# A change to a kernel

A Trainium2 kernel in raw Bass. Each change is traced through the code before it is run; then its result is given, and at the end why.

## The inputs

From the reference program:

~~~python
D_MODEL = 1024
BATCH = 1
SEQ = 512
DEPTH = 2
N_MIXERS = 2
CONV_WIDTH = 31
N_HEADS = 16
N_KV_HEADS = 2
HEAD_DIM = 64
GROUP = N_HEADS // N_KV_HEADS
WINDOW = 128
BLOCK = WINDOW
QKV_DIM = (N_HEADS + 2 * N_KV_HEADS) * HEAD_DIM
ATTN_DIM = N_HEADS * HEAD_DIM
D_FF = 4 * D_MODEL
REL_BUCKETS = 32
REL_MAX_DIST = 128
NORM_EPS = 1e-6
N_CONV_LAYERS = (DEPTH + 1) // 2
N_ATTN_LAYERS = DEPTH // 2
NEG_INF = -1e30
kernel_name = "hybrid_conformer_conv_swa_sink_trunk"
_drawn_inputs = setup_inputs
def setup_inputs(seed: int = 0) -> dict:
    key = jax.random.key(seed)
    ks = iter(jax.random.split(key, 32))
    f32 = jnp.float32
    def nrm(shape, scale):
        return jax.random.normal(next(ks), shape, f32) * scale
    NC, NA = N_CONV_LAYERS, N_ATTN_LAYERS
    return {
        "x": nrm((BATCH, SEQ, D_MODEL), 1.0),
        "conv_norm_g": 1.0 + nrm((NC, D_MODEL), 0.02),
        "conv_w_in": nrm((NC, D_MODEL, 2 * D_MODEL), D_MODEL ** -0.5),
        "conv_b_in": nrm((NC, 2 * D_MODEL), 0.02),
        "conv_dw": nrm((NC, CONV_WIDTH, D_MODEL), CONV_WIDTH ** -0.5),
        "conv_dw_b": nrm((NC, D_MODEL), 0.02),
        "conv_ln_g": 1.0 + nrm((NC, D_MODEL), 0.02),
        "conv_ln_b": nrm((NC, D_MODEL), 0.02),
        "conv_w_out": nrm((NC, D_MODEL, D_MODEL), D_MODEL ** -0.5),
        "conv_b_out": nrm((NC, D_MODEL), 0.02),
        "attn_norm_g": 1.0 + nrm((NA, D_MODEL), 0.02),
        "w_qkv": nrm((NA, D_MODEL, QKV_DIM), D_MODEL ** -0.5),
        "b_qkv": nrm((NA, QKV_DIM), 0.02),
        "q_norm_g": 1.0 + nrm((NA, HEAD_DIM), 0.02),
        "k_norm_g": 1.0 + nrm((NA, HEAD_DIM), 0.02),
        "sinks": nrm((NA, N_HEADS), 0.5),
        "w_o": nrm((NA, ATTN_DIM, D_MODEL), ATTN_DIM ** -0.5),
        "b_o": nrm((NA, D_MODEL), 0.02),
        "rel_bias": nrm((REL_BUCKETS, N_HEADS), 0.5),
        "mlp_norm_g": 1.0 + nrm((DEPTH, D_MODEL), 0.02),
        "w_up": nrm((DEPTH, D_MODEL, D_FF), D_MODEL ** -0.5),
        "w_down": nrm((DEPTH, D_FF, D_MODEL), D_FF ** -0.5),
    }
def setup_inputs(seed=0):
    import zlib
    import numpy as np
    out = dict(_drawn_inputs(seed))
    spreads = {}
    factors = {'conv_norm_g': 4.096,
     'conv_b_in': 4.003,
     'conv_ln_g': 3.842,
     'conv_ln_b': 4.53,
     'conv_b_out': 2.7,
     'attn_norm_g': 8.0,
     'b_qkv': 4.722,
     'q_norm_g': 8.0,
     'k_norm_g': 8.0,
     'sinks': 64.0,
     'b_o': 24.765}
    for name, (base, spread) in spreads.items():
        noise = np.random.default_rng([zlib.crc32(name.encode()), seed]).standard_normal(out[name].shape)
        drawn = base * np.exp(spread * noise) if base else spread * noise
        out[name] = __import__('jax').numpy.asarray(drawn.astype(out[name].dtype))
    for name, factor in factors.items():
        out[name] = (out[name] * factor).astype(out[name].dtype)
    return out
~~~

## The kernel

This version passes the check below. Parts that the changes do not touch are left out, as marked.

~~~python
from contextlib import ExitStack
import numpy as np
import concourse.bass as bass
from concourse import mybir
ALU = mybir.AluOpType
ACT = mybir.ActivationFunctionType
AX = mybir.AxisListType
F32 = mybir.dt.float32
F32R = mybir.dt.float32r
P = 128
D = 1024
T = 512
KT = D // P
TAPS = 31
PAD = TAPS - 1
HEADS = 16
HD = 64
BLOCKS = T // P
FF = 4 * D
HALF_TILES = FF // P // 2
EPS = 1e-6
NEG = -1e30
REL_BUCKETS = 32
# ... lines 24 to 26 left out
C_OUT = C_IN + 2 * D // CHUNK
C_MLP0 = C_OUT + D // CHUNK
MLP_CHUNKS = FF // CHUNK + FF // D * D // CHUNK
C_KV = C_MLP0 + MLP_CHUNKS
C_Q = C_KV + 1
C_O = C_Q + D // CHUNK
C_MLP1 = C_O + D // CHUNK
CHUNKS = C_MLP1 + MLP_CHUNKS
_cols = dict(conv_g=KT, b_in=2 * KT, dw=TAPS * KT, dw_b=KT, ln_g=KT, ln_b=KT, b_out=KT, attn_g=KT,
             b_qkv=KT + 2, q_g=1, k_g=1, b_o=KT, mlp_g=2 * KT)
COL = {}
_at = 0
for _name, _n in _cols.items():
    COL[_name] = _at
    _at += _n
N_PAR = _at
N_CONST = P + P + P + 2
RV = 3 * P
# ... lines 45 to 52 stand in the diff
        base = [(nc.sbuf_base + 63) // 64 * 64]
        def at(name, shape, dt, offset):
            assert offset + 4 * int(np.prod(shape[1:])) <= nc.sbuf_usable_end, name
            names[name] = (nc.alloc_sbuf_tensor_at(name, shape, dt, offset=offset), offset)
            return names[name][0]
        def sb(name, shape, dt=F32):
            offset = base[0]
            base[0] += (4 * int(np.prod(shape[1:])) + 31) // 32 * 32
            return at(name, shape, dt, offset)
        def sem(name):
            return ctx.enter_context(nc.semaphore(name))
        X = sb("residual", [P, KT, T])
        AH = sb("act_hi", [P, KT, T], F32R)
        AL = sb("act_lo", [P, KT, T], F32R)
        RAW = [sb(f"w_raw{s}", [P, KT, CHUNK]) for s in range(2)]
        WH = [sb(f"w_hi{s}", [P, KT, CHUNK], F32R) for s in range(2)]
        WL = [sb(f"w_lo{s}", [P, KT, CHUNK], F32R) for s in range(2)]
        PAR = sb("params", [P, N_PAR])
        CON = sb("consts", [P, N_CONST])
        ONES, IDENT, HEAD_ONES = CON[:, 0:P], CON[:, P:2 * P], CON[:, 2 * P:3 * P]
        HEAD_COLS = CON[:, 3 * P:3 * P + 2]
        SQ = sb("squares", [P, 2, T])
        SS = sb("square_sum", [P, T])
        Z = sb("mean_square", [P, T])
        R2 = sb("rstd_squared", [P, T])
        R = sb("rstd", [P, T])
        TM = sb("scaled", [P, 2, T])
        RB = sb("relu", [P, 2, T])
        VB = sb("relu_squared", [P, 2, T])
        BIAS = sb("bias", [P, HEADS, 2 * P])
        SINK = sb("sinks", [P, HEADS])
        GB = sb("q_gain_bias", [P, KT])
        region = base[0]
        HH = sb("hidden_hi", [P, HALF_TILES, T], F32R)
# ... lines 87 to 93 stand in the diff
        RL = sb("ln_rstd", [P, T])
# ... lines 95 to 103 stand in the diff
        KSH = sb("k_stack_hi", [P, 2, T], F32R)
        KSL = sb("k_stack_lo", [P, 2, T], F32R)
        VH = sb("v_hi", [P, BLOCKS, P], F32R)
        VL = sb("v_lo", [P, BLOCKS, P], F32R)
        QST = [sb(f"q_stack{s}", [P, 2, T], F32R) for s in range(2)]
        PH = [sb(f"probs_hi{s}", [P, 2, 2, P], F32R) for s in range(2)]
        LG = sb("logits", [P, RING, 2, 2 * P + 8])
        assert base[0] <= region_end
        base[0] = region_end
        PL = [at(f"probs_lo{s}", [P, 2, 2, P], F32R, names["relu_squared"][1] + 4 * T * s) for s in range(2)]
        NM = sb("neg_max", [P, RING, 2])
        RS = sb("prob_sum", [P, RING, 2])
        RI = sb("prob_scale", [P, RING, 2])
        RQ = sb("q_scale", [P, 2, 2 * BLOCKS])
        QZ = sb("q_square_sum", [P, 4, 2 * BLOCKS])
        assert base[0] <= nc.sbuf_usable_end
        prep = names["relu_squared"][1]
        OHOT = at("onehot", [REL_BUCKETS, P], F32, prep)
        RELB = at("rel_bias_in", [REL_BUCKETS, HEADS], F32, prep + 4 * P)
        RVT = at("bias_rows", [HEADS, RV], F32, prep + 4 * (P + HEADS))
        PS = [ctx.enter_context(nc.psum_tensor(f"bank{b}", [P, T], F32)) for b in range(8)]
# ... lines 125 to 129 left out
        tile_mm = sem("tile_mm")
        a_hi = sem("a_hi")
        a_lo = sem("a_lo")
        sq_done = sem("sq_done")
        ss_acc = sem("ss_acc")
        stat_mm = sem("stat_mm")
        r2_done = sem("r2_done")
        r_done = sem("r_done")
        dve_step = sem("dve_step")
# ... lines 139 to 144 stand in the diff
        yn_done, silu_done, z_hi, z_lo = sem("yn_done"), sem("silu_done"), sem("z_hi"), sem("z_lo")
        x_done = sem("x_done")
        tm_done = sem("tm_done")
        relu_done = sem("relu_done")
        hh_done, v_done, h_lo = sem("hh_done"), sem("v_done"), sem("h_lo")
        bias_mm, rows_done, rows_out, bias_in = (sem("bias_mm"), sem("rows_done"),
                                                 sem("rows_out"), sem("bias_in"))
        kv_scaled, k_biased, v_biased = (sem("kv_scaled"), sem("k_biased"),
# ... lines 153 to 168 left out
        def par(name, i=0):
            return PAR[:, COL[name] + i:COL[name] + i + 1]
        def bias_of(head, lo):
            first = BIAS[:, head, 2 * P - 1 - lo:2 * P - lo]
            return bass.AP(first.tensor, first.offset, [first.ap[0], [-1, 2 * P - lo]])
        def parx(name, i):
            return PAR[:, bass.ds(COL[name] + i, 1)]
# ... lines 176 to 179 left out
        def _(sp):
# ... lines 181 to 188 left out
            with sp.Fori(1, CHUNKS // 2) as i:
                for s in range(2):
                    sp.wait_ge(w_split, 2 * i + s - 1)
                    sp.dma_start(RAW[s][:], w_all[bass.ds(2 * i + s, 1)].rearrange("a p k n -> (a p) k n")).then_inc(w_landed[s], 16)
# ... lines 193 to 198 left out
        def hi_of_chunk(act, c, s, landed, first=False):
            act.wait_ge(w_landed[s], 16 * landed)
            if not first:
                act.wait_ge(tile_mm, 2 * (c - 1))
            act.activation(WH[s][:], RAW[s][:], ACT.Copy).then_inc(w_hi_done, 1)
        def lo_of_chunk_part(eng, c, s, part, parts):
            ks = slice(part * KT // parts, (part + 1) * KT // parts)
            eng.wait_ge(w_hi_done, c + 1)
            ins = eng.tensor_tensor(out=WL[s][:, ks, :], in0=RAW[s][:, ks, :], in1=WH[s][:, ks, :].bitcast(F32),
                                    op=ALU.subtract)
            if part == parts - 1:
                ins.then_inc(w_split, 1)
        def lo_of_chunk(eng, c, s, handover=False):
            if handover:
                eng.wait_ge(w_split, c)
            eng.wait_ge(w_hi_done, c + 1)
            eng.tensor_tensor(out=WL[s][:], in0=RAW[s][:], in1=WH[s][:].bitcast(F32),
                              op=ALU.subtract).then_inc(w_split, 1)
        def make_operand_act(act, rnd, k, j, gain):
            act.wait_ge(ss_acc, (KT + 1) * rnd + k)
            act.activation(AH[:, k, :], X[:, k, :], ACT.Identity, scale=gain).then_inc(a_hi, 1)
            act.activation(SQ[:, j, :], X[:, k, :], ACT.Square).then_inc(sq_done, 1)
        def make_operand_dve(dve, rnd, k, gain):
            dve.wait_ge(a_hi, KT * rnd + k + 1)
            dve.scalar_tensor_tensor(out=AL[:, k, :], in0=X[:, k, :], scalar=gain,
                                     in1=AH[:, k, :].bitcast(F32), op0=ALU.mult,
                                     op1=ALU.subtract).then_inc(a_lo, 1)
        def clear_sum(pool, rnd):
            if rnd:
                pool.wait_ge(stat_mm, rnd)
            pool.memset(SS[:], 0.0).then_inc(ss_acc, 1)
        def add_square(pool, rnd, k, j):
            pool.wait_ge(sq_done, KT * rnd + k + 1)
            pool.wait_ge(ss_acc, (KT + 1) * rnd + k + 1)
            pool.tensor_tensor(out=SS[:], in0=SS[:], in1=SQ[:, j, :], op=ALU.add).then_inc(ss_acc, 1)
        def product(pe, bank, s, j, k, bh, bl, start, stop):
            wh, wl = WH[s][:, k, j * P:(j + 1) * P], WL[s][:, k, j * P:(j + 1) * P]
            pe.matmul(bank, wh, bh, start=start, stop=False)
            pe.matmul(bank, wh, bl, start=False, stop=False)
            return pe.matmul(bank, wl, bh, start=False, stop=stop)
        def chunk_by_k(pe, banks, s, bh, bl, wait_k):
            for k in range(KT):
                wait_k(k)
                for j in range(2):
                    mm = product(pe, banks[j][:], s, j, k, bh[:, k, :], bl[:, k, :], k == 0, k == KT - 1)
                    if k == KT - 1:
# ... lines 245 to 254 stand in the diff
            steps[s.name] = steps.get(s.name, 0) + 1
            instr.then_inc(s, 1)
            eng.wait_ge(s, steps[s.name])
        def project_pe(pe, c0, xb, bh, bl, ready, count):
            with pe.Fori(0, 2) as i:
                for s in range(2):
                    buf = (c0 + s) % 2
                    pe.wait_ge(w_split, c0 + 2 * i + s + 1)
# ... lines 263 to 266 left out
                    for j in range(2):
                        pe.wait_ge(x_done, xb + 4 * i + 2 * s + j + 1)
                        for k in range(KT):
                            mm = product(pe, PS[2 * s + j][:], buf, j, k, bh[:, k, :], bl[:, k, :],
                                         k == 0, k == KT - 1)
                        mm.then_inc(tile_mm, 1)
        def project_act(act, c0, xb, rnd, gain):
            with act.Fori(0, 2) as i:
                for s in range(2):
                    hi_of_chunk(act, c0 + 2 * i + s + 1, (c0 + s + 1) % 2, (c0 + s + 1) // 2 + i + 1)
                    for j in range(2):
                        k = 4 * i + 2 * s + j
                        act.wait_ge(x_done, BANK_CREDIT + xb + k + 1)
                        make_operand_act(act, rnd, k, j, parx(*gain(k)))
        def project_dve(dve, c0, xb, rnd, bias, gain):
            with dve.Fori(0, 2) as i:
                for s in range(2):
                    for j in range(2):
                        k = 4 * i + 2 * s + j
                        dve.wait_ge(tile_mm, 2 * c0 + k + 1)
                        dve.scalar_tensor_tensor(out=X[:, k, :], in0=PS[2 * s + j][:], scalar=parx(bias, k),
                                                 in1=X[:, k, :], op0=ALU.add, op1=ALU.add).then_inc(x_done, 1)
                        make_operand_dve(dve, rnd, k, parx(*gain(k)))
        def project_pool(pool, c0, xb, rnd):
            clear_sum(pool, rnd)
            with pool.Fori(0, 2) as i:
                for s in range(2):
                    lo_of_chunk(pool, c0 + 2 * i + s + 1, (c0 + s + 1) % 2)
                    for j in range(2):
                        add_square(pool, rnd, 4 * i + 2 * s + j, j)
        def mlp_pe(pe, l, c0, xb, rnd):
            for half in range(2):
                h0 = (2 * l + half) * HALF_TILES
                c = c0 + half * MLP_CHUNKS // 2
                with pe.Fori(0, 4) as i:
                    for s in range(2):
                        pe.wait_ge(w_split, c + 2 * i + s + 1)
                        if s == 0:
                            pe.wait_ge(relu_done, h0 + 4 * i + 2)
                            chunk_by_k(pe, PS[0:2], c0 % 2, AH, AL,
                                       lambda k: pe.wait_ge(a_lo, KT * rnd + k + 1))
                            continue
                        for j in range(2):
                            pe.wait_ge(relu_done, h0 + 4 * i + 2 * s + j + 1)
                            for k in range(KT):
                                mm = product(pe, PS[2 * s + j][:], (c0 + s) % 2, j, k, AH[:, k, :],
                                             AL[:, k, :], k == 0, k == KT - 1)
                            mm.then_inc(tile_mm, 1)
# ... lines 315 to 317 left out
                with pe.Fori(0, 4) as i:
                    for s in range(2):
                        pe.wait_ge(w_split, c + 2 * i + s + 1)
                        for j in range(2):
                            if s == 0:
                                pe.wait_ge(x_done, BANK_CREDIT + xb + half * KT + 2 * i + j - 1)
                            for k in range(KT):
                                if j == 0:
                                    pe.wait_ge(h_lo, h0 + KT * s + k + 1)
                                mm = product(pe, PS[4 + j][:], (c0 + s) % 2, j, k, HH[:, KT * s + k, :],
                                             HL[:, KT * s + k, :], s == 0 and k == 0, s == 1 and k == KT - 1)
                            mm.then_inc(tile_mm, 1)
        def mlp_act(act, l, c0, xb, nxt):
            for half in range(2):
                h0 = (2 * l + half) * HALF_TILES
                c = c0 + half * MLP_CHUNKS // 2
                with act.Fori(0, 4) as i:
                    for s in range(2):
                        hi_of_chunk(act, c + 2 * i + s + 1, (c0 + s + 1) % 2, (c + s + 1) // 2 + i + 1)
                        for j in range(2):
                            h = 4 * i + 2 * s + j
                            act.wait_ge(tile_mm, 2 * c + h + 1)
                            act.wait_ge(v_done, h0 + h + 1)
                            act.activation(RB[:, j, :], PS[2 * s + j][:], ACT.Relu).then_inc(relu_done, 1)
                            act.wait_ge(relu_done, BANK_CREDIT + h0 + h + 1)
                            act.activation(HH[:, h, :], RB[:, j, :], ACT.Square).then_inc(hh_done, 1)
                c += KT
                def down(i, last=False):
                    for s in range(2):
                        if not (last and s == 1):
                            hi_of_chunk(act, c + 2 * i + s + 1, (c0 + s + 1) % 2, (c + s + 1) // 2 + i + 1)
                    if half == 1 and nxt is not None:
                        for j in range(2):
                            act.wait_ge(x_done, BANK_CREDIT + xb + KT + 2 * i + j + 1)
                            make_operand_act(act, nxt[0], 2 * i + j, j, parx(nxt[1], 2 * i + j))
                if half == 1 and nxt is None:
                    with act.Fori(0, 3) as i:
                        down(i)
                    down(3, last=True)
                else:
                    with act.Fori(0, 4) as i:
                        down(i)
        def mlp_dve(dve, l, c0, xb, rnd, nxt):
            for half in range(2):
                h0 = (2 * l + half) * HALF_TILES
                c = c0 + half * MLP_CHUNKS // 2
                with dve.Fori(0, 4) as i:
                    for s in range(2):
                        lo_of_chunk(dve, c + 2 * i + s + 1, (c0 + s + 1) % 2, handover=True)
                        for j in range(2):
                            h = 4 * i + 2 * s + j
                            dve.wait_ge(relu_done, BANK_CREDIT + h0 + h + 1)
                            dve.tensor_tensor(out=VB[:, j, :], in0=RB[:, j, :], in1=RB[:, j, :],
                                              op=ALU.mult).then_inc(v_done, 1)
                            dve.wait_ge(v_done, RELU_CREDIT + h0 + h + 1)
                            dve.wait_ge(hh_done, h0 + h + 1)
                            dve.tensor_tensor(out=HL[:, h, :], in0=VB[:, j, :], in1=HH[:, h, :].bitcast(F32),
                                              op=ALU.subtract).then_inc(h_lo, 1)
# ... lines 376 to 379 left out
                def down(i, last=False):
                    for s in range(2):
                        if not (last and s == 1):
                            lo_of_chunk(dve, c + 2 * i + s + 1, (c0 + s + 1) % 2)
                    for j in range(2):
                        dve.wait_ge(tile_mm, 2 * (c + 2 * i + 1) + j + 1)
                        dve.tensor_tensor(out=TM[:, j, :], in0=PS[4 + j][:], in1=R2[:],
                                          op=ALU.mult).then_inc(tm_done, 1)
                        dve.wait_ge(tm_done, (2 * l + half) * KT + 2 * i + j + 1)
                        dve.tensor_tensor(out=X[:, 2 * i + j, :], in0=X[:, 2 * i + j, :], in1=TM[:, j, :],
                                          op=ALU.add).then_inc(x_done, 1)
                        if half == 1 and nxt is not None:
                            make_operand_dve(dve, nxt[0], 2 * i + j, parx(nxt[1], 2 * i + j))
                if half == 1 and nxt is None:
                    with dve.Fori(0, 3) as i:
                        down(i)
                    down(3, last=True)
                else:
                    with dve.Fori(0, 4) as i:
                        down(i)
        STEPS = KT * BLOCKS
        def keys_from(n):
            return P if n % BLOCKS == 0 else 0
        @block.tensor
# ... lines 404 to 420 stand in the diff
            glu_chunk(1, 1, first=True)
# ... lines 422 to 433 stand in the diff
            chunk_by_k(pe, PS[6:8], C_KV % 2, AH, AL, lambda k: pe.wait_ge(a_lo, KT * R_ATT + k + 1))
            pe.wait_ge(ss_acc, (KT + 1) * (R_ATT + 1))
            pe.matmul(PS[4][:], ONES, SS[:], start=True, stop=True).then_inc(stat_mm, 1)
            def q_part(jt, ks):
                c = C_Q + jt // 2
                if 0 in ks:
                    pe.wait_ge(w_split, c + 1)
                    if jt >= 2:
                        pe.wait_ge(q_z, jt - 1)
                for k in ks:
                    mm = product(pe, PS[jt % 2][:], c % 2, jt % 2, k, AH[:, k, :], AL[:, k, :],
                                 k == 0, k == KT - 1)
                if KT - 1 in ks:
                    mm.then_inc(tile_mm, 1)
            def q_sums(jt):
                pe.wait_ge(q_squared, jt + 1)
                for n in range(BLOCKS):
                    mm = pe.matmul(PS[jt % 2][:, 2 * n:2 * n + 2], RB[:, 1, n * P:(n + 1) * P], HEAD_COLS,
                                   start=True, stop=True)
                mm.then_inc(q_sum_mm, 1)
            q_part(0, range(KT))
            pe.wait_ge(k_biased, 2)
            pe.matmul(PS[5][:], HEAD_ONES, RB[:, 1, :], start=True, stop=True).then_inc(k_sum_mm, 1)
            pe.wait_ge(v_biased, 1)
            pe.wait_ge(r2_done, R_ATT + 1)
            for n in range(BLOCKS):
                mm = pe.transpose(PS[4][:, n * P:(n + 1) * P], VB[:, 0, n * P:(n + 1) * P], IDENT)
            mm.then_inc(v_turned, 1)
            q_part(1, range(KT))
            def scores(n):
# ... lines 464 to 472 left out
                for e in range(2):
# ... lines 474 to 476 left out
                    mm = pe.matmul(o, q, KSL[:, g, first_key:(b + 1) * P], start=False, stop=True)
                mm.then_inc(s_mm, 1)
            def turn(n):
# ... lines 480 to 484 left out
                for e in range(2):
                    for kb in range(keys_from(n) // P, 2):
                        mm = pe.transpose(PS[4 + n % 2][:, (2 * e + kb) * P:(2 * e + kb + 1) * P],
                                          LG[:, n % RING, e, kb * P:(kb + 1) * P], IDENT)
                mm.then_inc(t_mm, 1)
            def values(n):
# ... lines 491 to 496 left out
                for kb in kbs:
# ... lines 498 to 501 left out
                    mm = pe.matmul(o, VL[:, kblock, :], ph, start=False, stop=kb == 1)
                mm.then_inc(pv_mm, 1)
# ... lines 504 to 520 left out
        @block.scalar
        def _(act):
            for dst, src in ((PAR, params), (CON, consts), (OHOT, onehot), (RELB, rel_bias)):
                act.dma_start(dst[:], src).then_inc(small_landed, 16)
            act.dma_start(SINK[:], sinks.broadcast_to([P, HEADS])).then_inc(small_landed, 16)
            act.wait_ge(small_landed, SMALL)
            for k in range(KT):
                act.wait_ge(x_landed[k // 2], 16)
# ... lines 529 to 550 stand in the diff
                act.wait_ge(yc_done, m + 1)
                if m >= 2:
                    act.wait_ge(var_mm, m - 1)
                act.activation(SQ[:, m % 2, :], Y[:, m, :], ACT.Square).then_inc(ysq_done, 1)
            act.wait_ge(rl_inv, 1)
            act.activation(RL[:], MU[:], ACT.Sqrt).then_inc(rl_done, 1)
            for m in range(KT):
                act.wait_ge(yn_done, m + 1)
                act.activation(Y[:, m, :], Y[:, m, :], ACT.Silu, bias=par("ln_b", m),
                               scale=par("ln_g", m)).then_inc(silu_done, 1)
                act.wait_ge(silu_done, m + 1)
                act.activation(ZH[:, m, :], Y[:, m, :], ACT.Copy).then_inc(z_hi, 1)
            project_act(act, C_OUT, 0, R_MLP0, lambda k: ("mlp_g", k))
            mlp_act(act, 0, C_MLP0, KT, (R_ATT, "attn_g"))
            for jt in range(KT):
                ins = act.activation(GB[:, jt:jt + 1], par("b_qkv", 2 + jt), ACT.Identity, scale=par("q_g"))
            ins.then_inc(gb_done, 1)
            hi_of_chunk(act, C_Q, C_Q % 2, C_Q // 2 + 1)
# ... lines 569 to 571 left out
            act.activation(RB[:, 0, :], TM[:, 0, :], ACT.Identity, bias=par("b_qkv", 0)).then_inc(k_biased, 1)
            act.activation(RB[:, 1, :], TM[:, 0, :], ACT.Square, bias=par("b_qkv", 0)).then_inc(k_biased, 1)
            act.wait_ge(kv_scaled, 2)
            act.activation(VB[:, 0, :], TM[:, 1, :], ACT.Identity, bias=par("b_qkv", 1)).then_inc(v_biased, 1)
            act.wait_ge(k_inv, 1)
            act.activation(Z[:], VB[:, 1, :], ACT.Sqrt).then_inc(k_rstd, 1)
            act.preload_act_table_set("natural_log_exp_and_others")
            act.wait_ge(v_turned, 1)
            act.activation(VH[:], PS[4][:].rearrange("p (n d) -> p n d", n=BLOCKS), ACT.Copy).then_inc(vh_done, 1)
            act.wait_ge(gb_done, 1)
            def q_bias(jt):
# ... lines 583 to 587 left out
                act.activation(RB[:, 0, :], TM[:, 0, :], ACT.Identity, bias=GB[:, jt:jt + 1],
                               scale=par("q_g")).then_inc(q_biased, 1)
# ... lines 590 to 593 left out
                act.activation(RB[:, 1, :], TM[:, 0, :], ACT.Square, bias=par("b_qkv", 2 + jt)).then_inc(q_squared, 1)
            def q_rsqrt(jt):
# ... lines 596 to 600 left out
                act.activation(QZ[:, 2, :], QZ[:, 1, :], ACT.Exp, scale=-0.5).then_inc(q_r0, 1)
            def exps(n):
# ... lines 603 to 606 left out
                for e in range(2):
                    row = LG[:, n % RING, e, lo:2 * P + 1]
                    ins = act.activation(row, row, ACT.Exp, bias=NM[:, n % RING, e:e + 1],
                                         accum_out=RS[:, n % RING, e:e + 1])
                ins.then_inc(e_done, 1)
            def probs_hi(n):
# ... lines 613 to 617 left out
                act.activation(PH[n % 2][:, :, kb:2, :], t[:, :, kb:2, :], ACT.Copy).then_inc(ph_done, 1)
            def outs_hi(p):
# ... lines 620 to 623 left out
                for e in range(2):
                    dst = OH[e * HD:(e + 1) * HD, jt, half * 2 * P:(half + 1) * 2 * P]
                    ins = act.activation(dst.rearrange("p (n q) -> p n q", n=2), o[:, :, e, :], ACT.Copy)
                ins.then_inc(o_hi, 1)
            q_bias(0)
            q_rsqrt(0)
            hi_of_chunk(act, C_Q + 1, (C_Q + 1) % 2, (C_Q + 1) // 2 + 1)
            exps(0)
            for n in range(STEPS + 1):
# ... lines 633 to 643 left out
                if b == 0 and jt % 2 == 0 and C_Q + jt // 2 + 2 <= C_O:
                    c = C_Q + jt // 2 + 2
                    hi_of_chunk(act, c, c % 2, c // 2 + 1)
            project_act(act, C_O, 3 * KT, R_MLP1, lambda k: ("mlp_g", KT + k))
            mlp_act(act, 1, C_MLP1, 4 * KT, None)
        @block.vector
        def _(dve):
            dve.sem_inc(x_done, BANK_CREDIT)
            dve.sem_inc(relu_done, BANK_CREDIT)
# ... lines 653 to 660 stand in the diff
                if k == 1:
                    lo_of_chunk(dve, 0, 0)
            step(dve, dve.memset(RVT[:], NEG))
            dve.wait_ge(bias_mm, 1)
# ... lines 665 to 705 stand in the diff
            for n in range(KT + 2):
                if n < KT:
                    dve.tensor_tensor(out=Y[:, n, :], in0=Y[:, n, :], in1=RL[:], op=ALU.mult).then_inc(yn_done, 1)
                if n < 2:
                    continue
                m = n - 2
                dve.wait_ge(z_hi, m + 1)
                dve.tensor_tensor(out=ZL[:, m, :], in0=Y[:, m, :], in1=ZH[:, m, :].bitcast(F32),
                                  op=ALU.subtract).then_inc(z_lo, 1)
            project_dve(dve, C_OUT, 0, R_MLP0, "b_out", lambda k: ("mlp_g", k))
            mlp_dve(dve, 0, C_MLP0, KT, R_MLP0, (R_ATT, "attn_g"))
            dve.wait_ge(stat_mm, R_ATT + 1)
            step(dve, dve.tensor_scalar(Z[:], PS[4][:], 1.0 / D, EPS, ALU.mult, ALU.add))
            dve.reciprocal(R2[:], Z[:]).then_inc(r2_done, 1)
            dve.wait_ge(r_done, 2)
            for j in range(2):
                dve.wait_ge(tile_mm, 2 * C_KV + j + 1)
                dve.tensor_tensor(out=TM[:, j, :], in0=PS[6 + j][:], in1=R[:], op=ALU.mult).then_inc(kv_scaled, 1)
            dve.wait_ge(k_sum_mm, 1)
            step(dve, dve.tensor_scalar(Z[:], PS[5][:], 1.0 / HD, EPS, ALU.mult, ALU.add))
            dve.reciprocal(VB[:, 1, :], Z[:]).then_inc(k_inv, 1)
            dve.wait_ge(k_rstd, 1)
            dve.wait_ge(k_biased, 1)
            step(dve, dve.scalar_tensor_tensor(out=VB[:, 1, :], in0=RB[:, 0, :], scalar=par("k_g"), in1=Z[:],
                                               op0=ALU.mult, op1=ALU.mult))
            for g in range(2):
                src = VB[g * HD:(g + 1) * HD, 1, :]
                for h in range(2):
                    ins = dve.tensor_copy(KSH[h * HD:(h + 1) * HD, g, :], src)
            step(dve, ins)
            for g in range(2):
                src = VB[g * HD:(g + 1) * HD, 1, :]
                for h in range(2):
                    ins = dve.tensor_tensor(out=KSL[h * HD:(h + 1) * HD, g, :], in0=src,
                                            in1=KSH[g * HD:(g + 1) * HD, g, :].bitcast(F32), op=ALU.subtract)
            ins.then_inc(k_stacked, 1)
            dve.wait_ge(vh_done, 1)
            dve.tensor_tensor(out=VL[:], in0=PS[4][:].rearrange("p (n d) -> p n d", n=BLOCKS),
                              in1=VH[:].bitcast(F32), op=ALU.subtract).then_inc(v_done_all, 1)
            def q_scale(jt):
                dve.wait_ge(tile_mm, 2 * C_Q + jt + 1)
# ... lines 747 to 750 left out
                dve.tensor_tensor(out=TM[:, 0, :], in0=PS[jt % 2][:], in1=R[:], op=ALU.mult).then_inc(q_scaled, 1)
            def q_square_sum(jt):
# ... lines 753 to 755 left out
                dve.tensor_scalar(QZ[:, 0, :], PS[jt % 2][:, 0:2 * BLOCKS], float(HD * EPS), None,
                                  ALU.add).then_inc(q_z, 1)
            def q_stack(jt):
# ... lines 759 to 766 left out
                dve.tensor_tensor(out=st[0:HD, 1, :], in0=RB[HD:P, 0, :], in1=st[HD:P, 1, :].bitcast(F32),
                                  op=ALU.subtract).then_inc(q_stacked, 1)
            def q_norm(jt):
# ... lines 770 to 773 left out
                dve.scalar_tensor_tensor(out=RQ[:, jt % 2, :], in0=QZ[:, 3, :], scalar=1.5, in1=QZ[:, 2, :],
                                         op0=ALU.add, op1=ALU.mult).then_inc(q_r, 1)
            def logits(n):
# ... lines 777 to 781 left out
                for e in range(2):
                    ins = dve.scalar_tensor_tensor(
# ... lines 784 to 792 left out
            def probs_lo(n):
# ... lines 794 to 796 left out
                dve.tensor_tensor(out=PL[n % 2][:, :, kb:2, :], in0=t[:, :, kb:2, :],
                                  in1=PH[n % 2][:, :, kb:2, :].bitcast(F32), op=ALU.subtract).then_inc(pl_done, 1)
            def outs_lo(p):
# ... lines 800 to 803 left out
                for e in range(2):
                    at_ = (slice(e * HD, (e + 1) * HD), jt, slice(half * 2 * P, (half + 1) * 2 * P))
                    ins = dve.tensor_tensor(out=OL[at_].rearrange("p (n q) -> p n q", n=2), in0=o[:, :, e, :],
                                            in1=OH[at_].rearrange("p (n q) -> p n q", n=2).bitcast(F32),
                                            op=ALU.subtract)
                ins.then_inc(o_lo, 1)
# ... lines 810 to 836 left out
        @block.gpsimd
        def _(pool):
            clear_sum(pool, R_IN)
            for k in range(KT):
                add_square(pool, R_IN, k, k % 2)
            pool.memset(YS[:], 0.0).then_inc(ys_acc, 1)
            pool.wait_ge(rows_done, 1)
            pool.dma_start(scratch, RVT[:]).then_inc(rows_out, 16)
# ... lines 845 to 863 stand in the diff
                for j in range(2):
                    add_square(pool, R_ATT, 2 * i + j, j)
            lo_of_chunk(pool, C_Q, C_Q % 2, handover=True)
            def sink(n):
                jt = n // BLOCKS
                if n >= RING:
                    pool.wait_ge(t_mm, n - RING + 1)
                pool.tensor_copy(LG[:, n % RING, :, 2 * P:2 * P + 1],
                                 SINK[:, 2 * jt:2 * jt + 2].rearrange("p (e a) -> p e a", a=1)).then_inc(sink_in, 1)
            def normalise(n):
                pool.wait_ge(ri_done, n + 1)
                for e in range(2):
                    row = LG[:, n % RING, e, keys_from(n):2 * P]
                    ins = pool.tensor_scalar(row, row, RI[:, n % RING, e:e + 1], None, ALU.mult)
                ins.then_inc(p_done, 1)
            sink(0)
            lo_of_chunk(pool, C_Q + 1, (C_Q + 1) % 2)
# ... lines 881 to 889 left out
def kernel(**inputs):
# ... lines 891 to 897 left out
    def projection(w, first=0):
        return [chunked(w, c, c + P) for c in range(first, first + D, CHUNK)]
    def mlp(up, down):
        chunks = []
        for half in range(2):
            h = half * FF // 2
            chunks += [chunked(up, c, c + P) for c in range(h, h + FF // 2, CHUNK)]
            chunks += [chunked(down[r:r + D], c, c + P) for c in range(0, D, CHUNK)
                       for r in range(h, h + FF // 2, D)]
        return chunks
    w_in, w_qkv = a["conv_w_in"][0], a["w_qkv"][0]
    chunks = [chunked(w_in, c, D + c) for c in range(0, D, P)]
    chunks += projection(a["conv_w_out"][0])
    chunks += mlp(a["w_up"][0], a["w_down"][0])
    chunks += [chunked(w_qkv, D, D + P)] + projection(w_qkv) + projection(a["w_o"][0])
    chunks += mlp(a["w_up"][1], a["w_down"][1])
    assert len(chunks) == CHUNKS
# ... lines 915 to 947 left out
~~~

## The check

Each version is built for the chip and then run in the instruction-level simulator with its race detector on. The run must end, and the outputs must be finite and agree with the reference within bounds. A version can fail by a data race, a semaphore race, a deadlock, NaN or inf, wrong values, a read of memory that it has not written, or a refusal by the build. The simulator fills memory that was never written with NaN and refuses most reads of bytes that still belong to an earlier tile.

## Change 1, to the kernel above

~~~diff
--- before.py
+++ after.py
@@ -45,8 +45,16 @@
 BANK_CREDIT = 4
 RELU_CREDIT = 2
 GATE_CREDIT = 1
+PE_CONV_CREDIT = 1
+PRODUCT_CREDIT = 2
+POOL_TAPS = 8
+PE_TAPS = 6
+DVE_TAPS = TAPS - POOL_TAPS - PE_TAPS
+PE_FIRST = POOL_TAPS
+DVE_FIRST = POOL_TAPS + PE_TAPS
+DVE_STEPS = DVE_TAPS + 1
+TAP_CREDIT = 2 * DVE_STEPS
 RING = 3
-TAP_CREDIT = 1
 def build(nc, w_all, x_t, params, consts, onehot, rel_bias, sinks, scratch, out):
     with ExitStack() as ctx:
         names = {}
@@ -87,7 +95,6 @@
         HL = sb("hidden_lo", [P, HALF_TILES, T], F32R)
         region_end = base[0]
         base[0] = region
-        U = sb("glu", [P, KT, PAD + T])
         Y = sb("conv", [P, KT, T])
         YS = sb("conv_sum", [P, T])
         MU = sb("ln_mean", [P, T])
@@ -95,9 +102,21 @@
         TG = sb("gate_in", [P, T])
         SG = sb("gate", [P, T])
         TA = sb("glu_in", [P, T])
+        ZH = sb("conv_act_hi", [P, KT, T], F32R)
         ZL = sb("conv_act_lo", [P, KT, T], F32R)
         assert base[0] <= region_end
-        ZH = at("conv_act_hi", [P, KT, T], F32R, region)
+        GLU_LEN = PAD + T
+        zh, zl = names["conv_act_hi"][1], names["conv_act_lo"][1]
+        U = [at(f"glu{s}", [P, GLU_LEN], F32, zh + 4 * GLU_LEN * s) for s in range(2)]
+        DWH = at("dw_hi", [P, PE_TAPS * KT], F32R, zh + 8 * GLU_LEN)
+        DWL = at("dw_lo", [P, PE_TAPS * KT], F32, zh + 8 * GLU_LEN + 4 * PE_TAPS * KT)
+        UH = [at(f"glu_hi{s}", [P, GLU_LEN], F32R, zl + 4 * GLU_LEN * s) for s in range(2)]
+        UL = [at(f"glu_lo{s}", [P, GLU_LEN], F32R, zl + 4 * GLU_LEN * (2 + s)) for s in range(2)]
+        diag = zl + 16 * GLU_LEN
+        DGH = at("diag_hi", [P, PE_TAPS, P], F32R, diag)
+        DGL = at("diag_lo", [P, PE_TAPS, P], F32R, diag + 4 * PE_TAPS * P)
+        assert diag + 8 * PE_TAPS * P <= zl + 4 * KT * T
+        PR, CP = RB, TM
         base[0] = region
         OH = sb("attn_hi", [P, KT, T], F32R)
         OL = sb("attn_lo", [P, KT, T], F32R)
@@ -139,6 +158,9 @@
         pad_done = sem("pad_done")
         glu_free = sem("glu_free")
         gate_done, u_done, tap_done = sem("gate_done"), sem("u_done"), sem("tap_done")
+        uh_done, ul_done, diag_done = sem("uh_done"), sem("ul_done"), sem("diag_done")
+        dw_hi, dw_lo = sem("dw_hi"), sem("dw_lo")
+        prod_done, prod_added, pe_conv = sem("prod_done"), sem("prod_added"), sem("pe_conv")
         ys_acc, ln_mm, mu_done = sem("ys_acc"), sem("ln_mm"), sem("mu_done")
         yc_done, ysq_done, var_mm = sem("yc_done"), sem("ysq_done"), sem("var_mm")
         rl_inv, rl_done = sem("rl_inv"), sem("rl_done")
@@ -245,10 +267,10 @@
                         mm.then_inc(tile_mm, 1)
         def statistic(pe, rnd):
             pe.wait_ge(ss_acc, (KT + 1) * (rnd + 1))
-            pe.matmul(PS[6][:], ONES, SS[:], start=True, stop=True).then_inc(stat_mm, 1)
+            pe.matmul(PS[7][:], ONES, SS[:], start=True, stop=True).then_inc(stat_mm, 1)
         def rstd_squared(dve, rnd):
             dve.wait_ge(stat_mm, rnd + 1)
-            step(dve, dve.tensor_scalar(Z[:], PS[6][:], 1.0 / D, EPS, ALU.mult, ALU.add))
+            step(dve, dve.tensor_scalar(Z[:], PS[7][:], 1.0 / D, EPS, ALU.mult, ALU.add))
             dve.reciprocal(R2[:], Z[:]).then_inc(r2_done, 1)
         steps = {}
         def step(eng, instr, s=dve_step):
@@ -404,17 +426,28 @@
         def _(pe):
             pe.wait_ge(small_landed, SMALL)
             pe.matmul(PS[7][0:HEADS, 0:P], RELB[:], OHOT[:], start=True, stop=True).then_inc(bias_mm, 1)
+            def glu_tile(m, s, j, first=False):
+                if not first:
+                    pe.wait_ge(glu_free, 2 * m - 2 - j)
+                for k in range(KT):
+                    mm = product(pe, PS[2 * s + j][:], s, j, k, AH[:, k, :], AL[:, k, :], k == 0, k == KT - 1)
+                mm.then_inc(tile_mm, 1)
+            def conv_taps(m, s):
+                pe.wait_ge(ul_done, m + 1)
+                pe.wait_ge(diag_done, m + 1)
+                pe.wait_ge(tap_done, TAP_CREDIT + DVE_STEPS * (m - 1))
+                for n in range(PE_TAPS):
+                    tap = PE_FIRST + n
+                    uh, ul = UH[s][:, tap:tap + T], UL[s][:, tap:tap + T]
+                    pe.matmul(PS[4 + s][:], DGH[:, n, :], uh, start=n == 0, stop=False)
+                    pe.matmul(PS[4 + s][:], DGH[:, n, :], ul, start=False, stop=False)
+                    mm = pe.matmul(PS[4 + s][:], DGL[:, n, :], uh, start=False, stop=n == PE_TAPS - 1)
+                mm.then_inc(pe_conv, 1)
             def glu_chunk(m, s, first=False):
                 pe.wait_ge(w_split, m + 1)
-                for n, j in enumerate((1, 0)):
-                    if not first:
-                        pe.wait_ge(glu_free, 2 * m + n - 3)
-                    for k in range(KT):
-                        if first:
-                            pe.wait_ge(a_lo, k + 1)
-                        mm = product(pe, PS[2 * s + j][:], s, j, k, AH[:, k, :], AL[:, k, :],
-                                     k == 0, k == KT - 1)
-                    mm.then_inc(tile_mm, 1)
+                glu_tile(m, s, 1, first)
+                conv_taps(m - 1, 1 - s)
+                glu_tile(m, s, 0, first)
             pe.wait_ge(w_split, 1)
             chunk_by_k(pe, PS[0:2], 0, AH, AL, lambda k: pe.wait_ge(a_lo, k + 1))
             statistic(pe, R_IN)
@@ -422,12 +455,13 @@
             with pe.Fori(1, KT // 2) as i:
                 for s in range(2):
                     glu_chunk(2 * i + s, s)
+            conv_taps(KT - 1, 1)
             pe.wait_ge(ys_acc, KT + 1)
             pe.wait_ge(r2_done, 1)
-            pe.matmul(PS[6][:], ONES, YS[:], start=True, stop=True).then_inc(ln_mm, 1)
+            pe.matmul(PS[7][:], ONES, YS[:], start=True, stop=True).then_inc(ln_mm, 1)
             for m in range(KT):
                 pe.wait_ge(ysq_done, m + 1)
-                pe.matmul(PS[7][:], ONES, SQ[:, m % 2, :], start=m == 0, stop=m == KT - 1).then_inc(var_mm, 1)
+                pe.matmul(PS[6][:], ONES, SQ[:, m % 2, :], start=m == 0, stop=m == KT - 1).then_inc(var_mm, 1)
             project_pe(pe, C_OUT, 0, ZH, ZL, z_lo, lambda k: k + 1)
             mlp_pe(pe, 0, C_MLP0, KT, R_MLP0)
             pe.wait_ge(w_split, C_KV + 1)
@@ -529,22 +563,44 @@
                 make_operand_act(act, R_IN, k, k % 2, par("conv_g", k))
                 if k == 1:
                     hi_of_chunk(act, 0, 0, 1, first=True)
+            taps = slice(COL["dw"] + PE_FIRST * KT, COL["dw"] + DVE_FIRST * KT)
+            act.activation(DWH[:], PAR[:, taps], ACT.Copy).then_inc(dw_hi, 1)
             def glu(m, s, landed):
-                hi_of_chunk(act, m + 1, 1 - s, landed)
                 act.wait_ge(glu_free, 2 * m + 1)
                 act.wait_ge(u_done, m)
                 act.activation(SG[:], TG[:], ACT.Sigmoid, bias=parx("b_in", KT + m)).then_inc(gate_done, 1)
+                hi_of_chunk(act, m + 1, 1 - s, landed)
+                conv_parts(m, s)
+            def conv_parts(m, s):
+                act.wait_ge(u_done, m + 1)
+                act.wait_ge(pe_conv, m)
+                act.activation(UH[s][:], U[s][:], ACT.Copy).then_inc(uh_done, 1)
+                act.wait_ge(tap_done, TAP_CREDIT + DVE_STEPS * (m - 1))
+                act.activation(CP[:, s, :], U[s][:, 0:T], ACT.Identity, scale=parx("dw", m),
+                               bias=parx("dw_b", m)).then_inc(prod_done, 1)
+                for n in range(1, POOL_TAPS):
+                    q = (POOL_TAPS - 1) * m + n - 1
+                    act.wait_ge(prod_added, q + 1)
+                    act.activation(PR[:, (s * (POOL_TAPS - 1) + n - 1) % 2, :], U[s][:, n:n + T], ACT.Identity,
+                                   scale=parx("dw", n * KT + m)).then_inc(prod_done, 1)
+                act.wait_ge(pe_conv, PE_CONV_CREDIT + m)
+                for n in range(PE_TAPS):
+                    act.activation(DGH[:, n, :], IDENT, ACT.Identity, scale=parx("dw", (PE_FIRST + n) * KT + m))
+                    ins = act.activation(DGL[:, n, :], IDENT, ACT.Identity, scale=DWL[:, bass.ds(n * KT + m, 1)])
+                ins.then_inc(diag_done, 1)
             hi_of_chunk(act, 1, 1, 1, first=True)
             act.wait_ge(r2_done, 1)
             act.activation(R[:], R2[:], ACT.Sqrt).then_inc(r_done, 1)
             act.wait_ge(glu_free, 1)
             act.activation(SG[:], TG[:], ACT.Sigmoid, bias=par("b_in", KT)).then_inc(gate_done, 1)
-            glu(1, 1, 2)
-            with act.Fori(1, KT // 2) as i:
+            act.wait_ge(dw_lo, 1)
+            conv_parts(0, 0)
+            with act.Fori(0, KT // 2 - 1) as i:
                 for s in range(2):
-                    glu(2 * i + s, s, i + 1 + s)
+                    glu(2 * i + s + 1, 1 - s, i + 2)
+            glu(KT - 1, 1, KT // 2 + 1)
             act.wait_ge(ln_mm, 1)
-            act.activation(MU[:], PS[6][:], ACT.Copy, scale=1.0 / D).then_inc(mu_done, 1)
+            act.activation(MU[:], PS[7][:], ACT.Copy, scale=1.0 / D).then_inc(mu_done, 1)
             act.preload_act_table(ACT.Sqrt)
             act.wait_ge(ss_acc, KT + 1)
             for m in range(KT):
@@ -653,8 +709,10 @@
             dve.sem_inc(v_done, RELU_CREDIT)
             dve.sem_inc(gate_done, GATE_CREDIT)
             dve.sem_inc(tap_done, TAP_CREDIT)
-            dve.memset(U[:, :, 0:PAD], 0.0).then_inc(pad_done, 1)
-            dve.wait_ge(pad_done, 1)
+            dve.sem_inc(pe_conv, PE_CONV_CREDIT)
+            dve.sem_inc(prod_added, PRODUCT_CREDIT)
+            for s in range(2):
+                dve.memset(U[s][:, 0:PAD], 0.0).then_inc(pad_done, 1)
             dve.wait_ge(small_landed, SMALL)
             for k in range(KT):
                 make_operand_dve(dve, R_IN, k, par("conv_g", k))
@@ -665,41 +723,60 @@
             dve.tensor_copy(RVT[:, P - 1:2 * P - 1], PS[7][0:HEADS, 0:P]).then_inc(rows_done, 1)
             rstd_squared(dve, R_IN)
             dve.wait_ge(r_done, 1)
-            def glu_and_conv(m, s):
+            def glu_scale(m, s):
                 dve.wait_ge(tile_mm, 2 * m + 1)
                 dve.wait_ge(gate_done, GATE_CREDIT + m)
                 dve.tensor_tensor(out=TG[:], in0=PS[2 * s + 1][:], in1=R[:], op=ALU.mult).then_inc(glu_free, 1)
                 dve.wait_ge(tile_mm, 2 * m + 2)
                 dve.tensor_tensor(out=TA[:], in0=PS[2 * s][:], in1=R[:], op=ALU.mult).then_inc(glu_free, 1)
+            def glu_gate(m, s):
                 dve.wait_ge(glu_free, 2 * m + 2)
                 dve.wait_ge(gate_done, GATE_CREDIT + m + 1)
-                dve.scalar_tensor_tensor(out=U[:, m, PAD:PAD + T], in0=TA[:], scalar=parx("b_in", m), in1=SG[:],
+                if not (isinstance(m, int) and m == 0):
+                    dve.wait_ge(prod_added, PRODUCT_CREDIT + (POOL_TAPS - 1) * (m - 1))
+                dve.scalar_tensor_tensor(out=U[s][:, PAD:PAD + T], in0=TA[:], scalar=parx("b_in", m), in1=SG[:],
                                          op0=ALU.add, op1=ALU.mult).then_inc(u_done, 1)
-                dve.wait_ge(u_done, m + 1)
-                n = 0
-                for tap in range(TAPS):
-                    src, w, acc = U[:, m, tap:tap + T], parx("dw", tap * KT + m), PS[4 + tap % 2][:]
-                    dve.wait_ge(tap_done, TAP_CREDIT + (TAPS + 1) * m + max(n - 1, 0))
-                    if tap == 0:
-                        ins = dve.tensor_scalar(acc, src, w, parx("dw_b", m), ALU.mult, ALU.add)
-                    elif tap == 1:
-                        ins = dve.tensor_scalar(acc, src, w, None, ALU.mult)
-                    else:
-                        dst = Y[:, m, :] if tap == TAPS - 1 else acc
-                        ins = dve.scalar_tensor_tensor(out=dst, in0=src, scalar=w, in1=acc, op0=ALU.mult, op1=ALU.add)
-                    ins.then_inc(tap_done, 1)
-                    n += 1
-                dve.wait_ge(tap_done, TAP_CREDIT + (TAPS + 1) * m + TAPS)
-                dve.tensor_tensor(out=Y[:, m, :], in0=Y[:, m, :], in1=PS[5][:], op=ALU.add).then_inc(tap_done, 1)
-            with dve.Fori(0, KT // 2) as i:
+            def glu_lo(m, s):
+                dve.wait_ge(uh_done, m + 1)
+                dve.tensor_tensor(out=UL[s][:], in0=U[s][:], in1=UH[s][:].bitcast(F32),
+                                  op=ALU.subtract).then_inc(ul_done, 1)
+            def conv(m, s, between):
+                for n in range(DVE_TAPS):
+                    tap = DVE_FIRST + n
+                    acc = PS[4 + s] if n % 2 == 0 else PS[6]
+                    dst, more = acc[:], acc[:]
+                    dve.wait_ge(tap_done, TAP_CREDIT + DVE_STEPS * m + n - 1)
+                    if n == 0:
+                        dve.wait_ge(pe_conv, PE_CONV_CREDIT + m + 1)
+                    if n == 1:
+                        dve.wait_ge(prod_added, PRODUCT_CREDIT + (POOL_TAPS - 1) * (m + 1))
+                        more = CP[:, s, :]
+                    if n == DVE_TAPS - 1:
+                        dst = Y[:, m, :]
+                    dve.scalar_tensor_tensor(out=dst, in0=U[s][:, tap:tap + T], scalar=parx("dw", tap * KT + m),
+                                             in1=more, op0=ALU.mult, op1=ALU.add).then_inc(tap_done, 1)
+                    for f in between.get(n, ()):
+                        f()
+                dve.wait_ge(tap_done, TAP_CREDIT + DVE_STEPS * m + DVE_TAPS)
+                dve.tensor_tensor(out=Y[:, m, :], in0=Y[:, m, :], in1=PS[6][:], op=ALU.add).then_inc(tap_done, 1)
+            def tile_step(m, s):
+                glu_scale(m, s)
+                conv(m - 1, 1 - s, {1: [lambda: glu_gate(m, s)], 5: [lambda: glu_lo(m, s)]})
+            dve.wait_ge(pad_done, 2)
+            glu_scale(0, 0)
+            glu_gate(0, 0)
+            glu_lo(0, 0)
+            with dve.Fori(0, KT // 2 - 1) as i:
                 for s in range(2):
-                    glu_and_conv(2 * i + s, s)
+                    tile_step(2 * i + s + 1, 1 - s)
+            tile_step(KT - 1, 1)
+            conv(KT - 1, 1, {})
             dve.wait_ge(mu_done, 1)
-            dve.wait_ge(tap_done, TAP_CREDIT + (TAPS + 1) * KT)
+            dve.wait_ge(tap_done, TAP_CREDIT + DVE_STEPS * KT)
             for m in range(KT):
                 dve.tensor_tensor(out=Y[:, m, :], in0=Y[:, m, :], in1=MU[:], op=ALU.subtract).then_inc(yc_done, 1)
             dve.wait_ge(var_mm, KT)
-            step(dve, dve.tensor_scalar(Z[:], PS[7][:], 1.0 / D, EPS, ALU.mult, ALU.add))
+            step(dve, dve.tensor_scalar(Z[:], PS[6][:], 1.0 / D, EPS, ALU.mult, ALU.add))
             dve.wait_ge(yc_done, KT)
             dve.reciprocal(MU[:], Z[:]).then_inc(rl_inv, 1)
             dve.wait_ge(rl_done, 1)
@@ -845,19 +922,31 @@
             pool.wait_ge(rows_out, 16)
             pool.dma_start(BIAS[:], bass.AP(scratch.tensor, 0, [[1, P], [RV, HEADS], [1, 2 * P]])
                            ).then_inc(bias_in, 16)
-            lo_of_chunk(pool, 1, 1, handover=True)
-            def add_conv(m, s):
-                lo_of_chunk(pool, m + 2, s)
-                pool.wait_ge(tap_done, TAP_CREDIT + (TAPS + 1) * (m + 1))
+            pool.wait_ge(dw_hi, 1)
+            taps = slice(COL["dw"] + PE_FIRST * KT, COL["dw"] + DVE_FIRST * KT)
+            pool.tensor_tensor(out=DWL[:], in0=PAR[:, taps], in1=DWH[:].bitcast(F32),
+                               op=ALU.subtract).then_inc(dw_lo, 1)
+            def add_products(m, s, handover=False):
+                lo_of_chunk(pool, m + 1, 1 - s, handover)
+                for n in range(1, POOL_TAPS):
+                    q = (POOL_TAPS - 1) * m + n - 1
+                    pool.wait_ge(prod_done, POOL_TAPS * m + n + 1)
+                    pool.wait_ge(prod_added, PRODUCT_CREDIT + q)
+                    pool.tensor_tensor(out=CP[:, s, :], in0=CP[:, s, :],
+                                       in1=PR[:, (s * (POOL_TAPS - 1) + n - 1) % 2, :],
+                                       op=ALU.add).then_inc(prod_added, 1)
+            def add_channels(m):
+                pool.wait_ge(tap_done, TAP_CREDIT + DVE_STEPS * (m + 1))
                 pool.wait_ge(ys_acc, m + 1)
                 pool.tensor_tensor(out=YS[:], in0=YS[:], in1=Y[:, m, :], op=ALU.add).then_inc(ys_acc, 1)
+            add_products(0, 0, handover=True)
+            add_products(1, 1)
             with pool.Fori(0, KT // 2 - 1) as i:
                 for s in range(2):
-                    add_conv(2 * i + s, s)
-            add_conv(KT - 2, 0)
-            pool.wait_ge(tap_done, TAP_CREDIT + (TAPS + 1) * KT)
-            pool.wait_ge(ys_acc, KT)
-            pool.tensor_tensor(out=YS[:], in0=YS[:], in1=Y[:, KT - 1, :], op=ALU.add).then_inc(ys_acc, 1)
+                    add_products(2 * i + s + 2, s)
+                    add_channels(2 * i + s)
+            add_channels(KT - 2)
+            add_channels(KT - 1)
             project_pool(pool, C_OUT, 0, R_MLP0)
             clear_sum(pool, R_ATT)
             with pool.Fori(0, KT // 2) as i:
~~~

### Trace

1. The diff, in order.
- Constants: POOL_TAPS 8, PE_TAPS 6, DVE_TAPS 17, DVE_STEPS 18, TAP_CREDIT 36.
- SBUF: `U`, `UH`, `UL`, `DGH`, `DGL`, `DWH`, `DWL` overlay `ZH`/`ZL`; `PR` is `RB` and `CP` is `TM`.
- New semaphores: `uh_done`, `ul_done`, `diag_done`, `dw_hi`, `dw_lo`, `prod_done`, `prod_added`, `pe_conv`.
- `statistic` and `rstd_squared`: PS[6] becomes PS[7].
- PE: `glu_tile`, `conv_taps` into PS[4+s]; layer-norm sum to PS[7], variance to PS[6].
- ACT: `DWH`, `glu`, `conv_parts`; `MU` is read from PS[7].
- DVE: credits, pads, `glu_scale`/`glu_gate`/`glu_lo`/`conv`; variance is read from PS[6].
- Pool: `DWL`, `add_products`, `add_channels`.

2. Overlay sizes. One GLU buffer is 542*4 = 2168 B. In `ZH`: 4336 + 192 + 192 = 4720 of 16384 B. In `ZL`: 8672 + 6144 = 14816 of 16384 B, as the assert demands. The region trades 17344 B of `U` for 16384 B of `ZH`. `ZH` is written only after conv 7 and the layer norm, and `ZL` after DVE has waited for the last `pe_conv`. Space closes.

3. Who uses PS[7] at the start? PE opens with `pe.matmul(PS[7][0:HEADS, 0:P], RELB[:], OHOT[:], ...).then_inc(bias_mm, 1)`. DVE reads it with `dve.tensor_copy(RVT[:, P - 1:2 * P - 1], PS[7][0:HEADS, 0:P]).then_inc(rows_done, 1)`, after all eight `make_operand_dve`, a memset and `bias_mm`. PE then runs `chunk_by_k` and `statistic(pe, R_IN)`, which now writes all of `PS[7][:]`. Does anything hold that write until the copy has read the bank?

4. PE's waits between the bias matmul and that write: `w_split` 1, `a_lo` 1 to 8, and `ss_acc` 9.
- `w_split` 1 comes from `lo_of_chunk(dve, 0, 0)` at k == 1, before the copy in DVE order.
- `a_lo` 8 is the last operand on DVE, also before the memset and the copy.
- `ss_acc` 9 comes from Pool's `add_square(pool, R_IN, k, k % 2)`, which depends on `sq_done` from ACT. Pool's `pool.wait_ge(rows_done, 1)` stands after those adds, so it cannot pass on the copy's completion.
- ACT's operand loop waits on `small_landed`, `x_landed` and `ss_acc`, with weight landing for chunk 0; none follows the copy.
So no chain leads from `rows_done` to the statistic matmul. In the old code this matmul wrote PS[6], and the next write to PS[7] came only in the variance step, far behind the copy.

5. Could timing still be enough? After `a_lo` 8, DVE has a memset with its own wait, then the copy; PE has the k = 7 products, then the statistic. That usually favours the copy, but it is a margin and not an order. The Trainium skill's PSUM page says a TensorE write and a VectorE read on one bank and quadrant at once are a `PSUM_COLLISION`, and asks for a semaphore guard by bank. Partitions 0 to 15 lie in quadrant 0 of bank 7, which the statistic covers. If PE won, the bias rows would be mean squares. This is an unordered write after read.

6. The other end of PS[7]: `rstd_squared` waits `stat_mm`, and the layer-norm sum waits `r2_done` 1, so that reuse is ordered. MLP statistics use bank 7 while projection and MLP products use banks 0 to 5; `project_pe` for the attention output reads operands made by draining the attention banks. Some attention lines are left out; nothing printed conflicts.

7. `conv_taps(m, s)`, bank 4+s. Its wait is `tap_done` >= 36 + 18(m-1). m = 0: 18, met by the credit. m = 2: 54, conv 0 complete, the last user of PS[4]. m = 7: 144, convs 0 to 5 complete. DVE's n = 0 waits `pe_conv` 1 + m + 1. Closed.

8. `conv` on DVE: n = 0 adds into PS[4+s], n = 1 starts PS[6] from `CP`, and n = 16 is even and writes `Y`. Each n waits for 36 + 18m + n - 1, so step n-2 has ended. The final add waits for all 17. The next conv's n = 1 waits for 36 + 18(m+1), which includes that add, before overwriting PS[6]. Closed.

9. Products: q = 7m + n - 1, and the `PR` slot parity (7s + n - 1) % 2 equals q % 2 since s = m % 2. ACT waits `prod_added` >= q + 1, with credit 2 meaning q - 1 adds, so product q - 2 is consumed. Pool waits `prod_done` >= 8m + n + 1. DVE waits 2 + 7(m+1) before taking `CP`. `CP`'s rewrite waits for conv m-2. Closed.

10. `U[s]` rewrite for m: products of m-2 are added (`prod_added` 2 + 7(m-1)); conv m-2 has ended, by the n = 1 wait of conv m-1; `UH`'s read preceded `ul_done`. `UH` rewrite waits `pe_conv` >= m, so PE convs 0 to m-2 are over. The diagonals wait 1 + m, so conv m-1 is over. The pads wait for `pad_done` 2. `DWL` is waited for by `dw_lo`. Closed.

11. Deadlock? PE tile 1 needs `w_split` 2: ACT's chunk 1 high part and Pool's low part at the head of `add_products(0, 0)`. `conv_taps(0)` needs `ul_done` 1 and `diag_done` 1, both reachable from `u_done` 1. For middle m = 4, DVE's `tile_mm` 10 needs PE conv 3, whose `ul_done` 4 came from tile_step(3) and `diag_done` 4 from ACT and Pool, with only convs up to 1 needed by Pool first. For m = 7, ACT's landed argument is 5 = 8//2 + 1. Pool splits chunks 1 to 8, as before. No cycle.

12. `glu_tile` waits `glu_free` 2m - 2 - j: m = 2 gives 1 for PS[1] and 2 for PS[0], matching the scale order. For chunk 0, DVE first waits `r_done`, which follows the statistic and so both tiles. Closed.

13. Weighing: the convolution pipeline holds. The bank swap in `statistic` leaves the DVE read of the bias rows and the PE overwrite of PS[7] with no ordering semaphore. The forecast is a data race on PSUM bank 7 near the start. Wrong bias values would follow if PE actually got there first.

Verdict before the run: it fails with a data race (chance of passing: 6 in 100).

### Result

The version was refused by the build.

~~~text
AssertionError: SBUF tensor glu1_83 offset=189688 not aligned to 32
  line 1034, in kernel: build(nc, *args, scratch, out)
  line 110, in build: U = [at(f"glu{s}", [P, GLU_LEN], F32, zh + 4 * GLU_LEN * s) for s in range(2)]
  line 64, in at: names[name] = (nc.alloc_sbuf_tensor_at(name, shape, dt, offset=offset), offset)
~~~

## Trying a fix

The build refuses `glu1` at offset 189688 because it is not a multiple of 32. `U` places slot s at `zh + 4 * GLU_LEN * s`; `GLU_LEN` is 30 + 512 = 542, so the stride is 2168 bytes, 24 past a multiple of 32. Slot 0 is at 187520, which is 5860 * 32. Change 1 set this off: step 2 of the trace checked sizes only, and `at`, unlike `sb`, does not round. `UH` and `UL` repeat the stride. `DWH`, `DWL` and `diag` use 8 or 16 times `GLU_LEN`; 4336 is also off by 16. A repair needs a padded stride of 544 elements for every offset. The shapes must stay 542 wide, since `U[s][:]` is read whole and two added columns would never be written.

~~~diff
--- before.py
+++ after.py
@@ -108,10 +108,11 @@
         GLU_LEN = PAD + T
         zh, zl = names["conv_act_hi"][1], names["conv_act_lo"][1]
-        U = [at(f"glu{s}", [P, GLU_LEN], F32, zh + 4 * GLU_LEN * s) for s in range(2)]
-        DWH = at("dw_hi", [P, PE_TAPS * KT], F32R, zh + 8 * GLU_LEN)
-        DWL = at("dw_lo", [P, PE_TAPS * KT], F32, zh + 8 * GLU_LEN + 4 * PE_TAPS * KT)
-        UH = [at(f"glu_hi{s}", [P, GLU_LEN], F32R, zl + 4 * GLU_LEN * s) for s in range(2)]
-        UL = [at(f"glu_lo{s}", [P, GLU_LEN], F32R, zl + 4 * GLU_LEN * (2 + s)) for s in range(2)]
-        diag = zl + 16 * GLU_LEN
+        GLU_STRIDE = (GLU_LEN + 7) // 8 * 8
+        U = [at(f"glu{s}", [P, GLU_LEN], F32, zh + 4 * GLU_STRIDE * s) for s in range(2)]
+        DWH = at("dw_hi", [P, PE_TAPS * KT], F32R, zh + 8 * GLU_STRIDE)
+        DWL = at("dw_lo", [P, PE_TAPS * KT], F32, zh + 8 * GLU_STRIDE + 4 * PE_TAPS * KT)
+        UH = [at(f"glu_hi{s}", [P, GLU_LEN], F32R, zl + 4 * GLU_STRIDE * s) for s in range(2)]
+        UL = [at(f"glu_lo{s}", [P, GLU_LEN], F32R, zl + 4 * GLU_STRIDE * (2 + s)) for s in range(2)]
+        diag = zl + 16 * GLU_STRIDE
         DGH = at("diag_hi", [P, PE_TAPS, P], F32R, diag)
         DGL = at("diag_lo", [P, PE_TAPS, P], F32R, diag + 4 * PE_TAPS * P)
~~~

The stride becomes 2176 bytes, so the offsets 2176, 4352, 4544, 6528, 8704 and 11776 are all multiples of 32. The overlays end at 4736 bytes in `ZH` and 14848 in `ZL`, both below 16384, so the assert still holds. The refusal should go. The unordered reuse of `PS[7]` by `statistic` against the DVE copy of the bias rows, named in steps 3 to 5, remains and can now surface as a data race, so failure is more likely. Chance of passing: 17 in 100.

The patched version failed with a data race.

~~~text
PsumBankConflict: PSUM bank conflict (core 0): PE WRITE(bank7) and the earlier DVE READ(bank7) both use PSUM bank 7, partitions 0-31, and nothing orders them: the earlier instruction is DVE instruction #13 and engine PE is only synchronized with DVE instructions through #11. Two engines may not access one 2048-byte PSUM bank within the same 32-partition quadrant at the same time, reads included and whether or not their bytes overlap (here partitions 0-15 on DVE and 0-127 on PE): the bank is one single-ported RAM per partition and the hardware does not arbitrate. On trn2 the NEFF runs to completion and NRT reports TRAINIUM_NC_ERROR_TYPE_PSUM_COLLISION (NRT_EXEC_COMPLETED_WITH_ERR, code 1004), a colliding read can return corrupted data and a colliding Activation or DVE write is mostly dropped; measured for every pairing of a PE write, an Activation read or write and a DVE read or write in one block, clean across quadrants and across banks. Order the two with a semaphore wait, or put them on different banks. (neuron-cc's scheduler fences such pairs, in a pass concourse does not run; Til
~~~

### A second try, on top of the first

The alignment refusal is gone; it had hidden the race of steps 3 to 5. The message, whose end is cut, names a PE write and an earlier DVE read on bank 7, partitions 0-31. DVE #13 is the copy of `PS[7][0:HEADS, 0:P]` into `RVT`, after two pads, eight operands, chunk 0's low part and the `RVT` memset. PE is ordered only through #11, the last operand, by `a_lo` 8. Change 1 caused this by making `statistic` write `PS[7]` instead of `PS[6]`. A repair can order that first write after the copy. The copy already increments `rows_done`, so a PE wait for 1 before `statistic(pe, R_IN)` suffices. Inside `statistic` it would only repeat for later rounds, and going back to `PS[6]` would undo part of the bank plan.

~~~diff
--- before.py
+++ after.py
@@ -452,4 +452,5 @@
             pe.wait_ge(w_split, 1)
             chunk_by_k(pe, PS[0:2], 0, AH, AL, lambda k: pe.wait_ge(a_lo, k + 1))
+            pe.wait_ge(rows_done, 1)
             statistic(pe, R_IN)
             glu_chunk(1, 1, first=True)
~~~

The copy's own increment now orders the DVE read before the PE write. No cycle arises: the copy needs `bias_mm`, issued first on PE, and operands that need nothing from the statistic. `rows_done` is incremented once, and Pool's wait for it is unaffected. In the convolution and layer norm, the reuse of banks 6 and 7 is ordered by `r2_done`, `mu_done` and `yc_done`. The remaining risk lies in the long new pipeline, unseen beyond this early stop, and in left-out attention lines. Chance of passing: 82 in 100.

The patched version passed the check.

The last run confirms that one wait on `rows_done` ends the `PS[7]` race, with the padded stride in place; the patched version was not run on a chip. Both patches cure their faults, and the wait adds only the missing order. Given up are 8 bytes per partition for each of the six GLU buffers and any overlap of the first `statistic` with the copy. The printed lines show no other place to mend.

## Why change 1 failed

The rule that decides the build is that an SBUF tensor's offset must be a multiple of 32 bytes; the allocator's refusal states it. Before the change the convolution buffers came from `sb`, which rounds each size up, and the hand-placed `ZH` stood at `region`, already rounded.

The second rule is that two engines' accesses to one PSUM bank and quadrant need an order between them, reads included. The Trainium skill's PSUM page gives it. Before the change the first `statistic` wrote `PS[6]`, and the bias copy's bank, `PS[7]`, was not written again until the variance, which came after DVE's convolution.

On a chip. The build refuses this version, so no program exists and nothing reaches a chip.

The trace in hindsight. Step 2 went wrong. It computed "One GLU buffer is 542*4 = 2168 B" and then tested whether the sums fit and when `ZH` and `ZL` are written, but not the alignment of any offset, ending "Space closes." It assumed that `at` accepts any offset. The printed `sb` rounds every size with `+ 31) // 32 * 32`, while `at` takes its offset unrounded. Dividing 2168 by 32 leaves 24, which was the clue before the run. The step's totals, 4720, 14816 and 17344, are right.

Steps 3 and 4 hold: the race they found was the next fault once the offsets were mended, and the patched version, with the one wait that they found missing, passed. Step 13 forecast it as the first failure, but a refusal by the build is met before any race. Step 5 misnames what PE would have left in bank 7: sums of squares, since `rstd_squared` multiplies by `1.0 / D` only afterwards.

To carry over. When a change places SBUF tensors at hand-computed offsets instead of through an allocator that rounds sizes, take each offset modulo 32 as well as checking that the total fits. A remainder can appear wherever a size in bytes is not a multiple of 32, as with a padded row of 542 four-byte elements. When it also moves a result to another PSUM bank, find the last reads and writes of that bank by other engines in the same quadrants, and the wait that orders each before the new write.
